# A change to a kernel

A Trainium2 kernel in raw Bass. Each change is traced through the code before it is run; then its result is given, and at the end why.

## The inputs

From the reference program:

~~~python
D_MODEL = 1024
BATCH = 1
SEQ = 256
DEPTH = 1
N_HEADS_DIL = 6
N_HEADS_MOBA = 6
N_HEADS_MEM = 4
N_HEADS_MIX = N_HEADS_DIL + N_HEADS_MOBA + N_HEADS_MEM
HEAD_DIM = D_MODEL // N_HEADS_MIX
W_DIL = N_HEADS_DIL * HEAD_DIM
W_MOBA = N_HEADS_MOBA * HEAD_DIM
W_MEM = N_HEADS_MEM * HEAD_DIM
MIX_WIDTH = W_DIL + W_MOBA + W_MEM
IN_WIDTH = 3 * W_DIL + 3 * W_MOBA + W_MEM
DIL_CONFIGS = ((128, 1), (512, 4), (2048, 16))
BAND_BLOCK = 128
MOBA_BLOCK = 256
MOBA_TOPK = 3
MOBA_QBLOCK = 128
MEM_LEN = 256
PEER_HEADS = 8
PEER_NKEYS = 128
PEER_EXPERTS = PEER_NKEYS * PEER_NKEYS
PEER_TOPK = 16
PEER_DKEY = 256
PEER_CHUNK = 128
RMS_EPS = 1e-6
NEG_INF = -1e30
DEPTH_2 = 2
CHUNK = 64
Q_BLOCK = 128
EPS = 1e-6
HEAD_DIM_2 = 64
FOX_HEADS = 8
FOX_W = FOX_HEADS * HEAD_DIM_2
SB_HEADS = 8
SB_W = SB_HEADS * HEAD_DIM_2
MLA_HEADS = 8
MLA_Q_RANK = 384
MLA_KV_RANK = 256
MLA_NOPE = 64
MLA_ROPE = 32
MLA_V = 64
MLA_W = MLA_HEADS * MLA_V
ROPE_BASE = 10000.0
N_BRANCH = 3
def setup_inputs(seed=0):
    out = dict(first_inputs(seed))
    for name, value in second_inputs(seed + 1).items():
        if name != "x":
            out[name + "_2"] = value
    return out
def setup_inputs(seed=0):
    import zlib
    import numpy as np
    out = dict(_drawn_inputs(seed))
    spreads = {}
    factors = {'qg_dil': 4.753,
     'kg_dil': 4.646,
     'qg_moba': 3.911,
     'kg_moba': 4.167,
     'qg_mem': 4.331,
     'kg_mem': 3.908,
     'g_memtok': 3.229,
     'og_dil': 3.725,
     'og_moba': 3.534,
     'og_mem': 4.26,
     'g_ffn': 2.944,
     'g_mix_2': 2.832,
     'b_ada_2': 5.403,
     'g_mla_q_2': 8.0,
     'w_mla_uq_2': 2.874,
     'g_mla_kv_2': 8.0}
    for name, (base, spread) in spreads.items():
        noise = np.random.default_rng([zlib.crc32(name.encode()), seed]).standard_normal(out[name].shape)
        drawn = base * np.exp(spread * noise) if base else spread * noise
        out[name] = jnp.asarray(drawn.astype(out[name].dtype))
    for name, factor in factors.items():
        out[name] = (out[name] * factor).astype(out[name].dtype)
    return out
~~~

## The kernel

This version passes the check below. Parts that the changes do not touch are left out, as marked.

~~~python
import math
from contextlib import ExitStack
import numpy as np
import concourse.bass as bass
from concourse import mybir
F32 = mybir.dt.float32
F32R = mybir.dt.float32r
U32 = mybir.dt.uint32
I32 = mybir.dt.int32
ALU = mybir.AluOpType
ACT = mybir.ActivationFunctionType
AX_X = mybir.AxisListType.X
P = 128
D = 1024
DC = D // P
S = 256
# ... lines 17 to 21 left out
NLAYER = 2
FT = 22
NKEY = 128
LOWEST = -3.0e38
RING = 6
# ... lines 27 to 32 stand in the diff
S_OUT1 = S_MEM + MEM_K + MEM_V
S_PQ = S_OUT1 + W_OUT1
S_PEER = S_PQ + PEER_Q
S_LAYER = S_PEER + PEER_SLOTS
PEER_HALVES, GATE_HALVES, FFN_HALVES = 2 * PEER_SLOTS, 2 * 24, 6 * FT
L_HALVES = GATE_HALVES + FFN_HALVES
L_F, L_FQK, L_FV, L_KR, L_QL, L_KVL, L_SQK, L_SV, L_UQ, L_UK, L_UV, L_GATE, L_WO, L_OUT, L_FFN, L_SLOTS = (
# ... lines 40 to 47 stand in the diff
N_X, N_MEM, N_GROUP, N_PEER, N_LAYER, L_NORMS = 0, 1, 2, 5, 6, 4
LN_MIX, LN_CQ, LN_CKV, LN_FFN = range(4)
HEADS1, HEADS2, SBH = 16, 16, 8
M_OUT1, L_MIX = 8, 32
C_ONES, C_BONES, C_IDENT, C_TRI, C_CAUS, C_CHNK, C_SB01, C_SBNEG, C_IOTA, C_IOTA16, C_INV, C_KEEP = (
    int(x) for x in np.cumsum([0, 128, 128, 128, 128, 384, 384, 384, 384, 128, 16, 2]))
# ... lines 54 to 98 left out
VL_GMIX, VL_GFFN, VL_GQ, VL_GKV, VL_BADA, VL_BF, VL_COLS = (
    int(x) for x in np.cumsum([0, 8, 8, 3, 2, 48, 1]))
VN = V_LAYER + NLAYER * VL_COLS
def build(nc, stream, consts, early, vecs, x_in, mem_in, keys_in, pos_in, cond_in, sel_in, ada_in, out):
    with ExitStack() as ctx:
        def sb(name, shape, dt=F32):
            return ctx.enter_context(nc.sbuf_tensor(name, shape, dt))
        def sem(name):
            return ctx.enter_context(nc.semaphore(name))
        ring = sb("ring", [P, RING, 1024])
        xT = sb("xT", [P, DC, S])
        uT_at = nc.sbuf_base
        uT = sb("uT", [P, DC, S])
        cst = sb("cst", [P, C_KEEP])
        vec = sb("vec", [P, VN])
        mod = sb("mod", [P, NLAYER, ADA])
        gmod = sb("gmod", [P, NLAYER, 16])
        cond = sb("cond", [P, D])
        cosT = sb("cosT", [P, S])
        sinT = sb("sinT", [P, S])
        sq_at = nc.sbuf_base
        sq = sb("sq", [P, DC, S])
# ... lines 121 to 126 stand in the diff
        roots = sb("roots", [P, 2, 512])
        root, rstd = roots[:, 0, :], roots[:, 1, :]
        act2 = sb("act2", [P, 2, S])
        wgt2 = sb("wgt2", [P, 2, S])
        small = sb("small", [P, 64])
        arena = sb("arena", [P, NKEY * S])
        class Cut:
            def __init__(self):
                self.at = 0
# ... lines 136 to 145 left out
        cut = Cut()
# ... lines 147 to 149 left out
        shared_end = cut.at
        erl = cut(E_COLS)
        memT = cut(DC, S)
        bias = cut(12, 384)
        qk = cut(16, S)
        pairsq = cut(8, 512)
        v_dil = cut(2, 384)
        v_moba = cut(2, 384)
# ... lines 158 to 170 stand in the diff
        bests = cut(2, 8, 16)
        bestp = cut(2, 8, 16)
        pos_a = cut(2, 128)
        pos_b = cut(2, 128)
        posf = cut(2, 2, 128)
        picks = cut(3, 2, 128)
        gsum = cut(2, 8)
# ... lines 178 to 185 stand in the diff
        cut.at = shared_end
        fqk = cut(8, S)
        f_v = cut(2, 512)
# ... lines 189 to 212 left out
        bank = [ctx.enter_context(nc.psum_tensor(f"bank{i}", [P, 512], F32)) for i in range(8)]
        ONES = cst[:, C_ONES:C_ONES + P]
        BONES = cst[:, C_BONES:C_BONES + P]
        IDENT = cst[:, C_IDENT:C_IDENT + P]
        TRI = cst[:, C_TRI:C_TRI + P]
        loaded = [sem(f"slot{i}_loaded") for i in range(RING)]
# ... lines 219 to 231 left out
        tile_full = sem("tile_full")
        tile_out = sem("tile_evicted")
# ... lines 234 to 242 left out
        og_ready = sem("groups_normed")
        mix_full = sem("mix_full")
        mix_taken = sem("mix_taken")
# ... lines 246 to 252 stand in the diff
        half_begun = sem("half_slot_begun")
        hi_ready = sem("high_parts_ready")
        lo_ready = sem("low_parts_ready")
        usplit_ready = sem("normed_parts_ready")
        ada_used = sem("ada_used")
        sel_loaded = sem("head_rows_loaded")
        mod_ready = sem("mod_ready")
        acc_zero = sem("acc_zero")
        a_full = sem("expert_act_full")
        gelu_done = sem("gelu_done")
        w_ready = sem("expert_weight_ready")
        y_step = sem("expert_sum_step")
# ... lines 265 to 288 left out
        block = ctx.enter_context(nc.Block())
# ... lines 290 to 295 left out
        def _(sp):
            sp.dma_start(xT[:, :, :], x_in).then_inc(in_loaded, 16)
            sp.dma_start(cst[:, :], consts).then_inc(in_loaded, 16)
            sp.dma_start(vec[:, :], vecs).then_inc(in_loaded, 16)
            sp.dma_start(memT, mem_in).then_inc(in_loaded, 16)
            sp.dma_start(erl, early).then_inc(in_loaded, 16)
            sp.dma_start(cond[:, :], cond_in).then_inc(in_loaded, 16)
            sp.dma_start(pos_i[:, :], pos_in).then_inc(in_loaded, 16)
            for s in range(RING):
                sp.dma_start(ring[:, s, :], stream[s]).then_inc(loaded[s], 16)
            nfirst = (S_PEER // RING) - 1
            with sp.Fori(1, 1 + nfirst) as it:
                for s in range(RING):
                    sp.wait_ge(slot_begun, it * RING + (s + 2 - RING))
                    sp.dma_start(ring[:, s, :], stream[it * RING + s]).then_inc(loaded[s], 16)
            sp.wait_ge(mix_taken, M_OUT1)
            sp.dma_start(keysT, keys_in).then_inc(keys_loaded, 16)
            with sp.Fori(1 + nfirst, NSLOT // RING) as it:
                for s in range(RING):
                    sp.wait_ge(slot_begun, it * RING + (s + 2 - RING))
                    sp.dma_start(ring[:, s, :], stream[it * RING + s]).then_inc(loaded[s], 16)
            sp.wait_ge(fin_ready, 1)
            sp.dma_start(out, uT[:, :, :]).then_inc(stored, 16)
            sp.wait_ge(stored, 16)
        @block.tensor
        def _(pe):
            def slot(n, uses=0):
                pe.wait_ge(loaded[n % RING], (uses + (n // RING + 1)) * 16)
                return ring[:, n % RING, :]
            def free_bank(t, more=0):
                if not isinstance(more, int) or t >= 2:
                    pe.wait_ge(tile_out, more + (t - 1))
                return bank[t % 2]
            def linear(n, t, src, kc, uses=0, more=0, width=P):
# ... lines 330 to 336 left out
                m.then_inc(tile_full, 1)
                return m
            def tokens_major(n, t, src, kc, per, width, uses=0, more=0):
                for c in range(kc):
                    if c % per == 0:
                        w = slot(n + c // per, uses)
                    if c == 0:
                        pe.wait_ge(tile_out, more + t) if (t or not isinstance(more, int)) else None
# ... lines 345 to 350 left out
                m.then_inc(tile_full, 2)
# ... lines 352 to 356 left out
            def attention(heads, n0, pair0, kind, more=0, pmore=0):
                def c(m, v):
                    return m + v
                def scores(a):
                    pe.wait_ge(score_read, more + max(n0, n0 + a - 1)) if (a >= 2 or not isinstance(more, int)) else None
# ... lines 362 to 412 left out
            for p in range(8):
# ... lines 414 to 416 left out
                pe.matmul(bank[2 + p % 2][:, :], BONES, pairsq[:, p, :], start=True, stop=True).then_inc(psum_ready, 1)
            pe.wait_ge(pnorm_ready, 8)
            pe.wait_ge(tile_out, T_PQ)
            def kind1(a):
                qt, kt, _, _, _, h = heads1[a]
# ... lines 422 to 439 left out
            square_sum(N_PEER, DC)
            pe.wait_ge(u_ready, 3)
            for j in range(PEER_Q):
                linear(S_PQ + j, T_PQ + j, uT, DC)
            pe.wait_ge(keys_loaded, 16)
            pe.wait_ge(tile_out, T_KEYS)
            for j in range(8):
                tt, g0 = j // 4, (j % 4) * 4
                b = free_bank(T_KEYS + j)
                for g in range(4):
                    side, h = (g0 + g) // 8, (g0 + g) % 8
# ... lines 451 to 472 stand in the diff
                    pe.matmul(bank[4 + b][:, :], act2[:, 0, 0:P], cst[:, C_IDENT:C_IDENT + 512],
                              start=True, stop=False, skip_group_check=True)
            def passes(h, before, outs, u, l, **flags):
                pe.wait_ge(lo_ready, before + (h + 1))
                for c in range(4):
                    cc = (h % 2) * 4 + c
                    hi = part_hi[:, h % 4, c * P:(c + 1) * P]
                    lo = part_lo[:, h % 4, c * P:(c + 1) * P]
                    o, first, last = outs(cc)
                    m = pe.matmul(o, hi, u(cc), start=first, stop=False, **flags)
                    if c == 0 and h % 2 == 0:
                        m.then_inc(slot_begun, 1)
                    m = pe.matmul(o, hi, l(cc), start=False, stop=False, **flags)
                    if c == 0:
# ... lines 487 to 518 stand in the diff
                    linear(S_LAYER + n, T_LAYER + t, src, kc, uses, tiles, width)
                square_sum(N_LAYER + LN_MIX, DC, l * L_NORMS)
                pe.wait_ge(u_ready, l * 2 + 4)
                lin(L_F, LT_F, uT, DC, 8)
                for j in range(8):
                    lin(L_FQK + j, LT_FQK + j, uT, DC)
                tokens_major(S_LAYER + L_FV, T_LAYER + LT_FV, uT, DC, 2, 512, uses, tiles)
                for n0, t0, k in ((L_KR, LT_KR, 2), (L_QL, LT_QL, 3), (L_KVL, LT_KVL, 2), (L_SQK, LT_SQK, 8)):
                    for j in range(k):
                        lin(n0 + j, t0 + j, uT, DC)
                tokens_major(S_LAYER + L_SV, T_LAYER + LT_SV, uT, DC, 2, 512, uses, tiles)
# ... lines 530 to 532 left out
                for j in range(8):
# ... lines 534 to 540 left out
                    m.then_inc(tile_full, 1)
                for j in range(4):
# ... lines 543 to 549 left out
                    m.then_inc(tile_full, 1)
                tokens_major(S_LAYER + L_UV, T_LAYER + LT_UV, kvlT, 2, 1, 512, uses, tiles)
                before = l * L_HALVES + PEER_HALVES
                with pe.Fori(0, 24 // RING) as it:
                    pe.wait_ge(usplit_ready, l * 2 + 2)
                    for s in range(RING):
# ... lines 556 to 560 left out
                        m.then_inc(tile_full, 1)
# ... lines 562 to 618 left out
                pe.wait_ge(usplit_ready, l * 2 + 3)
                before = l * L_HALVES + (PEER_HALVES + GATE_HALVES)
# ... lines 621 to 625 left out
                def ffn_up(f, k, more, before):
                    if f >= 2:
                        pe.wait_ge(silu_done, more + (f - 1))
                    ffn_in(k, 2 * (f % 2), before).then_inc(g_full, 1)
                    if f >= 2:
                        pe.wait_ge(h_ready, more + (f - 1))
                    ffn_in(k + 1, 1 + 2 * (f % 2), before).then_inc(up_full, 1)
# ... lines 633 to 641 left out
                pe.wait_ge(acc_zero, l + 2)
# ... lines 643 to 654 left out
        def _(act):
            def evict(t, dst, more=0, func=ACT.Copy, scale=1.0, bias=0.0, width=S, rows=P, cols=None):
                act.wait_ge(tile_full, more + (t + 1))
                src = bank[t % 2][0:rows, 0:width]
                return act.activation(dst, src, func, scale=scale, bias=bias).then_inc(tile_out, 1)
# ... lines 660 to 663 left out
            def attention(fulls, n0, more=0):
# ... lines 665 to 675 left out
                def copy(a):
# ... lines 677 to 680 left out
                    act.activation(pt_sb[:, a % 2, 0:w], bank[4 + a % 2][:, 0:w], ACT.Copy).then_inc(pt_copied, 1)
# ... lines 682 to 687 left out
            act.activation(cond[:, :], cond[:, :], ACT.Silu).then_inc(cond_ready, 1)
# ... lines 689 to 701 left out
            for p in range(8):
# ... lines 703 to 705 left out
                act.activation(root[:, :], bank[2 + p % 2][:, :], ACT.Sqrt, scale=1.0 / HD,
# ... lines 707 to 710 left out
            take_root(N_PEER, D)
            for j in range(PEER_Q):
                evict(T_PQ + j, qry[:, j, :])
# ... lines 714 to 765 stand in the diff
            act.activation(sinT[:, :], tab[:, 1, :], ACT.Sin).then_inc(rope_ready, 1)
            with act.Fori(0, NLAYER) as l:
                tiles = l * L_TILES
                def ev(t, dst, **kw):
                    return evict(T_LAYER + t, dst, tiles, **kw)
# ... lines 771 to 774 left out
                for tt in range(2):
                    ev(LT_FV + tt, f_v[:, tt, :], width=512)
# ... lines 777 to 797 left out
                uses = l * (L_SLOTS // RING)
# ... lines 799 to 820 left out
                def sb_exp(b):
                    act.wait_ge(ex_ready, l * SBH + b + 1)
                    act.activation(e_sb[:, b % 3, :], z_sb[:, b % 3, :], ACT.Exp).then_inc(a_ready, 1)
# ... lines 824 to 829 left out
                def silu(f, more):
# ... lines 831 to 833 left out
                    act.activation(act2[:, f % 2, :], bank[2 * (f % 2)][:, 0:S], ACT.Silu).then_inc(silu_done, 1)
                before = l * L_HALVES + (PEER_HALVES + GATE_HALVES)
                def ffn_high(k, it=0):
                    split_slot(S_LAYER + L_FFN + k, k, uses + it, before + it * 12)
# ... lines 838 to 841 left out
                with act.Fori(0, (FT - 2) // 2) as it:
                    for r in (2, 3):
                        for k in range(3 * r - 1, 3 * r + 2):
                            ffn_high(k, it)
# ... lines 846 to 851 stand in the diff
                v.tensor_tensor(sq[:, 0:chunks, :], src, src, ALU.mult).then_inc(sq_ready, 1)
            def norm(k, src, gain, dst, chunks, more=0, ready=None, shift=None):
                squares(src, chunks)
# ... lines 855 to 857 left out
                for c in range(chunks):
                    m = v.scalar_tensor_tensor(dst[:, c, :], src[:, c, :], gain(c), rstd[:, 0:S], ALU.mult, ALU.mult)
                if shift is not None:
# ... lines 861 to 866 left out
            def attention(heads, n0, pair0, mask, dst, more=0, pmore=0):
# ... lines 868 to 899 left out
                def take(a):
                    v.wait_ge(pv_full, more + n0 + a + 1)
                    v.tensor_copy(dst(a // 2), bank[6 + (a // 2) % 2][:, 0:S]).then_inc(out_taken, 1)
# ... lines 903 to 923 left out
            for p in range(8):
                v.wait_ge(tile_out, 14 if p < 7 else T_MEM + 2)
                pair = qk[:, 2 * p:2 * p + 2, :].rearrange("p a b -> p (a b)")
                v.tensor_tensor(pairsq[:, p, :], pair, pair, ALU.mult).then_inc(psq_ready, 1)
# ... lines 928 to 939 left out
            at = 0
            for g, n in enumerate((3, 3, 2)):
                part = oT[:, at:at + n, :]
# ... lines 943 to 946 left out
            def add_mix(j, more, gate):
                v.wait_ge(mix_full, more + (j + 1))
                jj = j % 8
                if gate is None:
                    return v.tensor_tensor(xT[:, jj, :], bank[4 + j % 2][:, 0:S], xT[:, jj, :], ALU.add)\
                        .then_inc(mix_taken, 1)
                return v.scalar_tensor_tensor(xT[:, jj, :], bank[4 + j % 2][:, 0:S], gate(jj), xT[:, jj, :],
                                              ALU.mult, ALU.add).then_inc(mix_taken, 1)
            for j in range(M_OUT1):
# ... lines 956 to 961 stand in the diff
                v.drain()
                for g in groups:
                    v.max_index(idx(g)[:, 0:8], val(g)[:, 0:8], src(g))
                    v.match_replace(rest(g), val(g)[:, 0:8], src(g), LOWEST)
                v.drain()
                for g in groups:
                    v.max(val(g)[:, 8:16], rest(g))
                v.drain()
                for g in groups:
                    v.max_index(idx(g)[:, 8:16], val(g)[:, 8:16], rest(g))
                v.drain()
            topi_u = topi.bitcast(U32)
# ... lines 974 to 988 stand in the diff
                v.tensor_tensor(bests[:, tt, :, :], bests[:, tt, :, :],
                                gsum[:, tt, :].unsqueeze(2).to_broadcast([P, 8, 16]), ALU.subtract)
                flat = bestp_u[:, tt, :, :].rearrange("p a b -> p (a b)")
                v.tensor_scalar(pos_a.bitcast(U32)[:, tt, :], flat, 4, None, ALU.logical_shift_right)
                v.tensor_scalar(pos_b.bitcast(U32)[:, tt, :], flat, 15, None, ALU.bitwise_and)
                v.drain()
                v.tensor_copy(posf[:, tt, 0, :], pos_a.bitcast(U32)[:, tt, :])
                v.tensor_copy(posf[:, tt, 1, :], pos_b.bitcast(U32)[:, tt, :])
                v.drain()
                eq3 = eq.rearrange("p (k a) -> p k a", a=16)
                eq4 = eq.rearrange("p (h k a) -> p h k a", h=8, a=16)
                for side in range(2):
# ... lines 1001 to 1003 left out
                    v.tensor_tensor(eq4, eq4,
                                    topi_f[:, tt, side * 8:side * 8 + 8, :].unsqueeze(2).to_broadcast([P, 8, 16, 16]),
                                    ALU.mult)
                    v.drain()
                    v.tensor_reduce(picks[:, side, tt, :], eq3, AX_X, ALU.add)
                    v.drain()
            v.drain().then_inc(cand_exp, 1)
            v.wait_ge(gate_exp, 1)
            v.tensor_reduce(gsum.rearrange("p a b -> p (a b)"), bests.rearrange("p a b c -> p (a b) c"), AX_X, ALU.add)
            v.drain()
            v.reciprocal(gsum, gsum)
            v.drain()
# ... lines 1016 to 1041 stand in the diff
                    v.tensor_tensor(part_lo[:, h % 4, :], ring[:, n % RING, (h % 2) * 512:(h % 2 + 1) * 512],
# ... lines 1043 to 1080 stand in the diff
                v.drain()
                for k, (col, gv) in enumerate(((8, VL_GMIX), (32, VL_GFFN))):
                    v.scalar_tensor_tensor(gmod[:, l, 8 * k:8 * k + 8], mod[:, l, col:col + 8], 1.0,
                                           vec[:, vl + gv:vl + gv + 8], ALU.add, ALU.mult)
            v.wait_ge(y_step, NKEY)
            for c in range(DC):
                v.tensor_tensor(xT[:, c, :], bank[4 + c // 2][:, (c % 2) * S:(c % 2 + 1) * S], xT[:, c, :], ALU.add)
# ... lines 1088 to 1115 left out
            with v.Fori(0, NLAYER) as l:
# ... lines 1117 to 1137 left out
                v.tensor_scalar(ncum[0:8, 1, :], ncum[0:8, 0, :], -1.0, None, ALU.mult).then_inc(cum_ready, 1)
                v.wait_ge(rope_ready, 1)
                v.wait_ge(tile_out, l * L_TILES + T_LAYER + LT_KVL + 2)
# ... lines 1141 to 1147 left out
                v.wait_ge(tile_out, l * L_TILES + T_LAYER + LT_UQ + 8)
# ... lines 1149 to 1157 left out
                v.tensor_tensor(u_lo[:, :, :], uT[:, :, :], u_hi[:, :, :], ALU.subtract).then_inc(usplit_ready, 1)
# ... lines 1159 to 1164 left out
                def take_z(b):
# ... lines 1166 to 1169 left out
                    v.tensor_copy(z, bank[2 + b % 2][:, 0:384]).then_inc(z_copied, 1)
                    v.drain()
                    v.scalar_tensor_tensor(e_sb[:, b % 3, :], z, -1.0, z, ALU.mult, ALU.max).then_inc(abs_ready, 1)
# ... lines 1173 to 1182 left out
                def exponent(b):
                    v.wait_ge(c_full, l * SBH + b + 1)
                    z = z_sb[:, b % 3, :]
                    v.tensor_tensor(z, z, bank[4 + b % 2][:, 0:384], ALU.subtract).then_inc(ex_ready, 1)
# ... lines 1187 to 1198 left out
                for br in range(3):
                    for j in range(8):
                        jj = br * 8 + j
                        v.wait_ge(mix_full, l * L_MIX + M_OUT1 + jj + 1)
                        if jj == 0:
                            v.wait_ge(tile_out, l * L_TILES + T_LAYER + L_TILES)
                        dst = merged[:, j, :] if br == 0 else prod[:, 0, :]
                        v.tensor_tensor(dst, bank[4 + jj % 2][:, 0:S], gates[:, jj, :], ALU.mult).then_inc(mix_taken, 1)
# ... lines 1207 to 1217 left out
                v.drain().then_inc(acc_zero, 1)
                v.tensor_copy(u_hi[:, :, :], uT[:, :, :])
                v.drain()
                v.tensor_tensor(u_lo[:, :, :], uT[:, :, :], u_hi[:, :, :], ALU.subtract).then_inc(usplit_ready, 1)
# ... lines 1222 to 1250 left out
def feature_tile(w):
    k, m = w.shape
    return w.reshape(k // P, P, m).transpose(1, 0, 2).reshape(P, -1)
def weight_stream(i):
    out = np.zeros((NSLOT, P, 1024), np.float32)
    at = [0]
    def put(block):
        out[at[0], :, :block.shape[1]] = block
        at[0] += 1
# ... lines 1260 to 1273 left out
    tiles(w[:, :wm])
    chunks(w[:, wm:], 4)
    tiles(i["w_out"][0])
# ... lines 1277 to 1285 stand in the diff
    for l in range(NLAYER):
        w = i["w_in_2"][l]
        fox, f, ql, kvl, kr, sbw, gate = np.split(w, np.cumsum([1536, 8, 384, 256, 32, 1536]), axis=1)
        put(feature_tile(f))
# ... lines 1290 to 1320 left out
def vectors(i):
    out = np.zeros((P, VN), np.float32)
    def put(at, a):
        out[:a.shape[0], at:at + a.shape[1]] = a
    put(V_GMIX, columns(i["g_mix"][0]))
    put(V_GMEM, columns(i["g_memtok"][0]))
    at = V_GQK
    for n, k in (("qg_dil", 3), ("kg_dil", 3), ("qg_moba", 3), ("kg_moba", 3), ("qg_mem", 2), ("kg_mem", 2)):
        put(at, np.tile(i[n][0], (k, 2)).T)
# ... lines 1330 to 1334 left out
    for l in range(NLAYER):
        at = V_LAYER + l * VL_COLS
# ... lines 1337 to 1371 left out
~~~

## The check

Each version is built for the chip and then run in the instruction-level simulator with its race detector on. The run must end, and the outputs must be finite and agree with the reference within bounds. A version can fail by a data race, a semaphore race, a deadlock, NaN or inf, wrong values, a read of memory that it has not written, or a refusal by the build. The simulator fills memory that was never written with NaN and refuses most reads of bytes that still belong to an earlier tile. The race detector takes semaphore waits and drains, with what follows from them, as order. Queue order serves between TensorE's matmuls and transposes, except in the row-tile case below; on another engine it does not order a compute instruction's write after an earlier compute instruction's read, whatever the distance. It also counts as data races, when nothing orders them, two engines on one PSUM bank and 32-partition quadrant, reads included; two matmuls from different row tiles of one tiling mode into one bank and quadrant; and two Pool instructions in which different Q7 cores both read or both write the same 16 partitions, the cores being counted from each operand's start partition. A wait on an engine's compute instruction covers its earlier compute instructions. Most reads of SBUF or PSUM bytes last written under another tensor's name are refused, padding included.

## Change 1, to the kernel above

~~~diff
--- before.py
+++ after.py
@@ -27,6 +27,7 @@
 W_IN_QK, W_IN_V, MEM_K, MEM_V, W_OUT1, PEER_Q = 14, 8, 2, 2, 8, 16
 ADA = 48
 PEER_SLOTS = 2 * NKEY
+AHEAD = 48
 S_QK = 0
 S_V = S_QK + W_IN_QK
 S_MEM = S_V + W_IN_V
@@ -40,8 +41,8 @@
     int(x) for x in np.cumsum([0, 1, 8, 4, 2, 3, 2, 8, 4, 4, 2, 2, 24, 12, 8, 3 * FT]))
 NSLOT = S_LAYER + NLAYER * L_SLOTS
 assert S_LAYER % RING == 0 and L_SLOTS % RING == 0
-T_QK, T_V, T_MEM, T_PQ, T_KEYS, T_TURN, T_LAYER = (
-    int(x) for x in np.cumsum([0, W_IN_QK, 4, 4, PEER_Q, 8, 3]))
+T_QK, T_V, T_MEM, T_PQ, T_KEYS, T_LAYER = (
+    int(x) for x in np.cumsum([0, W_IN_QK, 4, 4, PEER_Q, 8]))
 LT_F, LT_FQK, LT_FV, LT_KR, LT_QL, LT_KVL, LT_SQK, LT_SV, LT_UQ, LT_UK, LT_UV, LT_GATE, L_TILES = (
     int(x) for x in np.cumsum([0, 1, 8, 2, 2, 3, 2, 8, 2, 8, 4, 2, 24]))
 assert L_TILES % 2 == 0
@@ -121,6 +122,7 @@
         u_hi = nc.alloc_sbuf_tensor_at("u_hi", [P, DC, S], F32R, offset=sq_at)
         u_lo = nc.alloc_sbuf_tensor_at("u_lo", [P, DC, S], F32R, offset=uT_at)
         part_hi = sb("part_hi", [P, 4, 512], F32R)
+        lo_at = nc.sbuf_base
         part_lo = sb("part_lo", [P, 4, 512], F32R)
         w_hi = sb("w_hi", [P, 2, S], F32R)
         w_lo = sb("w_lo", [P, 2, S], F32R)
@@ -158,13 +160,19 @@
         v_mem = cut(2, 256)
         oT = cut(8, S)
         cut = Cut()
+        cut.at = AHEAD * S
+        qry_at = cut.at
         qry = cut(16, S)
         keysT = cut(16, 128)
+        query_end = cut.at
+        cut.at = qry_at
+        cand = cut(8, 256)
+        candr = cut(8, 256)
+        eq = cut(2048)
+        assert cut.at <= query_end
+        cut.at = query_end
         simi = cut(2, 16, 128)
-        simr = cut(2, 16, 128)
-        cand = cut(2, 8, 256)
-        candr = cut(2, 8, 256)
-        eq = cut(2048)
+        simr = cut(16, 128)
         topv = cut(2, 16, 16)
         topi_f = cut(2, 16, 16)
         topi = cut(2, 16, 16)
@@ -178,8 +186,8 @@
         search_end = cut.at
         G = arena[:, :].rearrange("p (i t) -> p i t", i=NKEY)
         pickT = roots[:, :, :].rearrange("p a b -> p (a b)")[:, 0:3 * S].rearrange("p (a b) -> p a b", a=3)
-        hot_i = sq[:, 0:4, :].rearrange("p a (b c) -> p (a b) c", b=2)
-        hot_j = sq[:, 4:8, :].rearrange("p a (b c) -> p (a b) c", b=2)
+        hots = nc.alloc_sbuf_tensor_at("one_hots", [P, 2, 8, P], F32, offset=lo_at)
+        hot_i, hot_j = hots[:, 0, :, :], hots[:, 1, :, :]
         ada_w = roots[:, :, :].rearrange("p a b -> p (a b)")
         ada_col = sb("ada_col", [P, 6])
         cut = Cut()
@@ -246,7 +254,11 @@
         cand_exp = sem("cand_shifted")
         gate_exp = sem("gate_exp_done")
         picks_ready = sem("picks_ready")
-        hot_ready = sem("one_hots_ready")
+        hot_ready = sem("row_one_hots_ready")
+        col_ready = sem("column_one_hots_ready")
+        turn_full = sem("picks_turned")
+        turn_out = sem("picks_evicted")
+        pg_scaled = sem("pick_grid_scaled")
         pg_full = sem("pick_grid_full")
         pg_out = sem("pick_grid_evicted")
         ada_loaded = sem("ada_loaded")
@@ -451,22 +463,6 @@
                     m = pe.matmul(b[:, g * P:(g + 1) * P], qry[:, 2 * h + side, tt * P:(tt + 1) * P],
                                   keysT[:, g0 + g, :], start=True, stop=True)
                 m.then_inc(tile_full, 1)
-            pe.wait_ge(picks_ready, 1)
-            for k in range(3):
-                b = free_bank(T_TURN + k)
-                for tt in range(2):
-                    m = pe.transpose(b[:, tt * P:(tt + 1) * P], picks[:, k, tt, :], IDENT)
-                m.then_inc(tile_full, 1)
-            pe.wait_ge(tile_out, T_LAYER)
-            pe.drain().then_inc(pg_full, 2)
-            with pe.Fori(0, S // 8) as it:
-                for q in range(2):
-                    pe.wait_ge(pg_out, it * 2 + (q + 1))
-                    pe.wait_ge(hot_ready, it * 2 + (q + 1))
-                    for t in range(4):
-                        m = pe.matmul(bank[q][:, t * P:(t + 1) * P], hot_j[:, q * 4 + t, :], hot_i[:, q * 4 + t, :],
-                                      start=True, stop=True)
-                    m.then_inc(pg_full, 1)
             def zero_sums():
                 pe.wait_ge(acc_zero, 1)
                 for b in range(4):
@@ -487,32 +483,63 @@
                         m.then_inc(half_begun, 1)
                     m = pe.matmul(o, lo, u(cc), start=False, stop=last, **flags)
                 return m
-            def expert_act(i, k, turns):
+            def expert_act(i, k, turns, slots=12):
                 more = turns * 6
                 if not isinstance(more, int) or i >= 2:
                     pe.wait_ge(gelu_done, more + i)
                 for h in (2 * k, 2 * k + 1):
-                    m = passes(h, turns * 24, lambda c: (bank[i % 2][:, 0:S], c == 0, c == DC - 1),
+                    m = passes(h, turns * (2 * slots), lambda c: (bank[i % 2][:, 0:S], c == 0, c == DC - 1),
                                lambda c: u_hi[:, c, :], lambda c: u_lo[:, c, :])
                 m.then_inc(a_full, 1)
-            def expert_sum(i, k, turns):
-                pe.wait_ge(w_ready, turns * 6 + (i + 1))
+            def expert_sum(i, k, turns, experts=6, slots=12):
+                pe.wait_ge(w_ready, turns * experts + (i + 1))
                 for h in (2 * k, 2 * k + 1):
-                    m = passes(h, turns * 24, lambda c: (bank[4 + c // 2][:, (c % 2) * S:(c % 2 + 1) * S], False, False),
+                    m = passes(h, turns * (2 * slots), lambda c: (bank[4 + c // 2][:, (c % 2) * S:(c % 2 + 1) * S], False, False),
                                lambda c: w_hi[:, i % 2, :], lambda c: w_lo[:, i % 2, :], skip_group_check=True)
                 m.then_inc(y_step, 1)
+            pe.wait_ge(tile_out, T_LAYER)
+            pe.wait_ge(usplit_ready, 1)
+            for i in range(6):
+                expert_act(i, i, 0)
+            with pe.Fori(1, AHEAD // 6 - 1) as it:
+                for r in range(6):
+                    expert_act(r, r, it, 6)
+            for i in range(AHEAD - 6, AHEAD):
+                if i == AHEAD - 2:
+                    pe.wait_ge(picks_ready, 1)
+                    for k in range(3):
+                        for tt in range(2):
+                            m = pe.transpose(bank[2 + k // 2][:, (k % 2) * S + tt * P:(k % 2) * S + (tt + 1) * P],
+                                             picks[:, k, tt, :], IDENT)
+                    m.then_inc(turn_full, 1)
+                expert_act(i, i, 0)
+            pe.wait_ge(turn_out, 1)
+            pe.wait_ge(gelu_done, AHEAD + 1)
+            pe.drain().then_inc(pg_full, 2)
+            with pe.Fori(0, S // 16) as it:
+                for q in range(4):
+                    pe.wait_ge(pg_out, it * 4 + (q + 1))
+                    pe.wait_ge(hot_ready, it * 4 + (q + 1))
+                    pe.wait_ge(col_ready, it * 4 + (q + 1))
+                    for t in range(4):
+                        x = (q % 2) * 4 + t
+                        m = pe.matmul(bank[q][:, t * P:(t + 1) * P], hot_j[:, x, :], hot_i[:, x, :],
+                                      start=True, stop=True)
+                    m.then_inc(pg_full, 1)
             zero_sums()
-            pe.wait_ge(pg_out, S // 4 + 2)
-            pe.wait_ge(usplit_ready, 1)
-            expert_act(0, 0, 0)
-            with pe.Fori(0, (NKEY - 2) // 6) as it:
+            with pe.Fori(0, AHEAD // 12) as it:
+                for r in range(12):
+                    expert_sum(r, AHEAD + r, it, 12, 12)
+            pe.wait_ge(pg_out, S // 4 + 4)
+            expert_act(AHEAD, 2 * AHEAD, 0)
+            with pe.Fori(0, (NKEY - AHEAD - 2) // 6) as it:
                 for r in range(1, 7):
-                    expert_act(r, 2 * r - 1, it)
-                    expert_sum(r - 1, 2 * r, it)
-            i = NKEY - 1
-            expert_act(i, 2 * i - 1, 0)
-            expert_sum(i - 1, 2 * i, 0)
-            expert_sum(i, 2 * i + 1, 0)
+                    expert_act(AHEAD + r, 2 * AHEAD + 2 * r - 1, it)
+                    expert_sum(AHEAD + r - 1, 2 * AHEAD + 2 * r, it)
+            i, k = NKEY - 1, 2 * (NKEY - AHEAD - 1)
+            expert_act(i, 2 * AHEAD + k - 1, 0)
+            expert_sum(i - 1, 2 * AHEAD + k, 0)
+            expert_sum(i, 2 * AHEAD + k + 1, 0)
             with pe.Fori(0, NLAYER) as l:
                 uses, tiles = l * (L_SLOTS // RING), l * L_TILES
                 def lin(n, t, src, kc, width=P):
@@ -714,52 +741,82 @@
             for j in range(8):
                 evict(T_KEYS + j, simi[:, j // 4, (j % 4) * 4:(j % 4) * 4 + 4, :].rearrange("p a b -> p (a b)"),
                       width=512)
-            act.wait_ge(cand_exp, 1)
-            act.activation(bests.rearrange("p a b c -> p (a b c)"), bests.rearrange("p a b c -> p (a b c)"),
-                           ACT.Exp).then_inc(gate_exp, 1)
-            for k in range(3):
-                evict(T_TURN + k, pickT[:, k, :])
-            act.drain().then_inc(pg_out, 2)
-            with act.Fori(0, S // 8) as it:
-                for q in range(2):
-                    act.wait_ge(pg_full, it * 2 + (q + 3))
-                    act.activation(G[:, :, bass.ds(it * 8 + q * 4, 4)],
-                                   bank[q][:, :].rearrange("p (t i) -> p i t", t=4), ACT.Copy).then_inc(pg_out, 1)
-            def gelu(i, more):
+            def gelu(i, more, dst=None):
                 act.wait_ge(a_full, more + (i + 1))
-                if not isinstance(more, int) or i >= 2:
+                if i >= AHEAD + 2:
                     act.wait_ge(w_ready, more + (i - 1))
-                act.activation(act2[:, i % 2, :], bank[i % 2][:, 0:S], ACT.Gelu).then_inc(gelu_done, 1)
+                act.activation(act2[:, i % 2, :] if dst is None else dst, bank[i % 2][:, 0:S], ACT.Gelu)\
+                    .then_inc(gelu_done, 1)
+            def split_half(n, h, uses, before):
+                act.wait_ge(loaded[n % RING], (uses + (n // RING + 1)) * 16)
+                if h >= 4 or not isinstance(before, int):
+                    act.wait_ge(half_begun, before + (h - 2))
+                act.activation(part_hi[:, h % 4, :], ring[:, n % RING, (h % 2) * 512:(h % 2 + 1) * 512],
+                               ACT.Copy).then_inc(hi_ready, 1)
             def split_slot(n, k, uses, before):
-                act.wait_ge(loaded[n % RING], (uses + (n // RING + 1)) * 16)
                 for h in (2 * k, 2 * k + 1):
-                    if h >= 4 or not isinstance(before, int):
-                        act.wait_ge(half_begun, before + (h - 2))
-                    act.activation(part_hi[:, h % 4, :], ring[:, n % RING, (h % 2) * 512:(h % 2 + 1) * 512],
-                                   ACT.Copy).then_inc(hi_ready, 1)
-            def high_parts(k, turns):
-                split_slot(S_PEER + k, k, turns * 2, turns * 24)
+                    split_half(n, h, uses, before)
+            def high_parts(k, turns, slots=12):
+                split_slot(S_PEER + k, k, turns * (slots // RING), turns * (2 * slots))
             act.drain().then_inc(gelu_done, 1)
             high_parts(0, 0)
             high_parts(1, 0)
-            gelu(0, 0)
-            high_parts(2, 0)
-            gelu(1, 0)
-            high_parts(3, 0)
-            def fetch_ada(r, it):
-                act.wait_ge(ada_used, it * 6 + (r + 1))
-                act.dma_start(ada_w, ada_in[it * 6 + r]).then_inc(ada_loaded, 16)
-            with act.Fori(0, NLAYER * ADA // 6) as it:
+            with act.Fori(0, AHEAD // 6 - 1) as it:
                 for r in range(6):
-                    fetch_ada(r, it)
-                    high_parts(2 * r + 4, it)
-                    gelu(2 + r, it * 6)
-                    high_parts(2 * r + 5, it)
-            with act.Fori(NLAYER * ADA // 6, (NKEY - 2) // 6) as it:
+                    high_parts(r + 2, it, 6)
+                    gelu(r, it * 6, G[:, bass.ds(it * 6 + r, 1), :].rearrange("p a b -> p (a b)"))
+            for i in range(AHEAD - 6, AHEAD):
+                if i == AHEAD - 3:
+                    act.wait_ge(cand_exp, 1)
+                    act.activation(bests.rearrange("p a b c -> p (a b c)"), bests.rearrange("p a b c -> p (a b c)"),
+                                   ACT.Exp).then_inc(gate_exp, 1)
+                if i < AHEAD - 1:
+                    high_parts(i + 2, 0)
+                if i == AHEAD - 1:
+                    act.wait_ge(turn_full, 1)
+                    act.activation(pickT[:, 0:2, :].rearrange("p a b -> p (a b)"), bank[2][:, :], ACT.Copy)
+                    act.activation(pickT[:, 2, :], bank[3][:, 0:S], ACT.Copy).then_inc(turn_out, 1)
+                gelu(i, 0, G[:, i, :])
+            act.drain().then_inc(pg_out, 4)
+            with act.Fori(0, S // 16) as it:
+                for q in range(4):
+                    act.wait_ge(pg_scaled, it * 4 + (q + 1))
+                    act.activation(G[:, AHEAD:NKEY, bass.ds(it * 16 + q * 4, 4)],
+                                   bank[q][:, :].rearrange("p (t i) -> p i t", t=4)[:, AHEAD:NKEY, :],
+                                   ACT.Copy).then_inc(pg_out, 1)
+            def fetch_ada(n, more):
+                act.wait_ge(ada_used, more + (n + 1))
+                act.dma_start(ada_w, ada_in[more + n]).then_inc(ada_loaded, 16)
+            high_parts(AHEAD + 1, 0)
+            fetch_ada(0, 0)
+            for k in range(2, 12):
+                high_parts(AHEAD + k, 0)
+                if k % 2:
+                    fetch_ada(k // 2, 0)
+            with act.Fori(1, AHEAD // 12) as it:
+                for k in range(12):
+                    high_parts(AHEAD + k, it)
+                    if k % 2:
+                        fetch_ada(k // 2, it * 6)
+            k0 = 2 * AHEAD
+            high_parts(k0, 0)
+            high_parts(k0 + 1, 0)
+            gelu(AHEAD, 0)
+            high_parts(k0 + 2, 0)
+            gelu(AHEAD + 1, 0)
+            high_parts(k0 + 3, 0)
+            turns = (NLAYER * ADA - AHEAD // 2) // 6
+            with act.Fori(0, turns) as it:
                 for r in range(6):
-                    high_parts(2 * r + 4, it)
-                    gelu(2 + r, it * 6)
-                    high_parts(2 * r + 5, it)
+                    fetch_ada(AHEAD // 2 + r, it * 6)
+                    high_parts(k0 + 2 * r + 4, it)
+                    gelu(AHEAD + 2 + r, it * 6)
+                    high_parts(k0 + 2 * r + 5, it)
+            with act.Fori(turns, (NKEY - AHEAD - 2) // 6) as it:
+                for r in range(6):
+                    high_parts(k0 + 2 * r + 4, it)
+                    gelu(AHEAD + 2 + r, it * 6)
+                    high_parts(k0 + 2 * r + 5, it)
             act.wait_ge(turn_ready, 1)
             act.dma_start(sel[0:8, :], sel_in).then_inc(sel_loaded, 16)
             act.activation(cosT[:, :], tab[:, 0, :], ACT.Sin)
@@ -846,6 +903,26 @@
                         silu(r, l * FT + it * 2)
                 ffn_high(3 * FT - 1)
             take_root(N_LAYER + NLAYER * L_NORMS, D)
+        @block.gpsimd
+        def _(pool):
+            def low_half(n, h, before):
+                pool.wait_ge(hi_ready, before + (h + 1))
+                pool.tensor_tensor(part_lo[:, h % 4, :], ring[:, n % RING, (h % 2) * 512:(h % 2 + 1) * 512],
+                                   part_hi[:, h % 4, :], ALU.subtract).then_inc(lo_ready, 1)
+            with pool.Fori(0, AHEAD // 6) as it:
+                for r in range(6):
+                    for h in (2 * r, 2 * r + 1):
+                        low_half(S_PEER + r, h, it * 12)
+            def column_hots(q, it):
+                pool.wait_ge(pg_full, it * 2 + (q + 1))
+                for t in range(4):
+                    m = pool.tensor_scalar(hot_j[:, q * 4 + t, :], cst[:, C_IOTA:C_IOTA + P],
+                                           pickT[:, 1, bass.ds(it * 8 + q * 4 + t, 1)], None, ALU.is_equal)
+                m.then_inc(col_ready, 1)
+            pool.wait_ge(turn_out, 1)
+            with pool.Fori(0, S // 8) as it:
+                for q in range(2):
+                    column_hots(q, it)
         @block.vector
         def _(v):
             def squares(src, chunks):
@@ -956,6 +1033,11 @@
                 add_mix(j, 0, None)
             v.drain()
             norm(N_PEER, xT[:, :, :], lambda c: vec[:, V_GFFN + c:V_GFFN + c + 1], uT, DC, 0, u_ready)
+            v.memset(act2[:, 0, 0:P], 0.0).then_inc(acc_zero, 1)
+            v.drain()
+            v.tensor_copy(u_hi[:, :, :], uT[:, :, :])
+            v.wait_ge(tile_full, T_KEYS)
+            v.tensor_tensor(u_lo[:, :, :], uT[:, :, :], u_hi[:, :, :], ALU.subtract).then_inc(usplit_ready, 1)
             def top16(groups, width, src, rest, val, idx):
                 for g in groups:
                     v.max(val(g)[:, 0:8], src(g))
@@ -974,15 +1056,16 @@
             bestp_u = bestp.bitcast(U32)
             for tt in range(2):
                 v.wait_ge(tile_out, T_KEYS + 4 * (tt + 1))
-                top16(range(16), 128, lambda g: simi[:, tt, g, :], lambda g: simr[:, tt, g, :],
+                top16(range(16), 128, lambda g: simi[:, tt, g, :], lambda g: simr[:, g, :],
                       lambda g: topv[:, tt, g, :], lambda g: topi_u[:, tt, g, :])
-                cnd = cand[:, tt, :, :].rearrange("p h (a b) -> p h a b", a=16)
+                cnd = cand.rearrange("p h (a b) -> p h a b", a=16)
+                v.wait_ge(tile_out, T_KEYS + 8)
                 v.tensor_tensor(cnd,
                                 topv[:, tt, 0:8, :].unsqueeze(3).to_broadcast([P, 8, 16, 16]),
                                 topv[:, tt, 8:16, :].unsqueeze(2).to_broadcast([P, 8, 16, 16]), ALU.add)
                 v.tensor_copy(topi_f[:, tt, :, :], topi_u[:, tt, :, :])
                 v.drain()
-                top16(range(8), 256, lambda g: cand[:, tt, g, :], lambda g: candr[:, tt, g, :],
+                top16(range(8), 256, lambda g: cand[:, g, :], lambda g: candr[:, g, :],
                       lambda g: bests[:, tt, g, :], lambda g: bestp_u[:, tt, g, :])
                 v.tensor_copy(gsum[:, tt, :], bests[:, tt, :, 0])
                 v.drain()
@@ -1016,26 +1099,32 @@
             v.tensor_tensor(picks[:, 2, :, :].rearrange("p t (h k) -> p (t h) k", h=8), bests.rearrange("p a b c -> p (a b) c"),
                             gsum.rearrange("p a b -> p (a b)").unsqueeze(2).to_broadcast([P, 16, 16]),
                             ALU.mult).then_inc(picks_ready, 1)
-            v.wait_ge(tile_out, T_LAYER)
-            with v.Fori(0, S // 8) as it:
-                for q in range(2):
-                    v.wait_ge(pg_full, it * 2 + (q + 1))
-                    v.tensor_tensor(hot_j[:, q * 4:q * 4 + 4, :],
-                                    cst[:, C_IOTA:C_IOTA + P].unsqueeze(1).to_broadcast([P, 4, P]),
-                                    pickT[:, 1, bass.ds(it * 8 + q * 4, 4)].unsqueeze(2).to_broadcast([P, 4, P]),
-                                    ALU.is_equal)
-                    for t in range(q * 4, q * 4 + 4):
-                        m = v.tensor_scalar(hot_i[:, t, :], cst[:, C_IOTA:C_IOTA + P],
-                                            pickT[:, 0, bass.ds(it * 8 + t, 1)], pickT[:, 2, bass.ds(it * 8 + t, 1)],
-                                            ALU.is_equal, ALU.mult)
-                    m.then_inc(hot_ready, 1)
-            v.wait_ge(pg_out, S // 4 + 2)
-            v.memset(act2[:, 0, 0:P], 0.0).then_inc(acc_zero, 1)
+            def row_hots(q, it):
+                v.wait_ge(pg_full, it * 4 + (q + 1))
+                for t in range(4):
+                    m = v.tensor_scalar(hot_i[:, (q % 2) * 4 + t, :], cst[:, C_IOTA:C_IOTA + P],
+                                        pickT[:, 0, bass.ds(it * 16 + q * 4 + t, 1)],
+                                        pickT[:, 2, bass.ds(it * 16 + q * 4 + t, 1)], ALU.is_equal, ALU.mult)
+                m.then_inc(hot_ready, 1)
+            def scale_grid(q, it):
+                v.wait_ge(pg_full, it * 4 + (q + 3))
+                part = G[:, 0:AHEAD, bass.ds(it * 16 + q * 4, 4)]
+                v.tensor_tensor(part, bank[q][:, :].rearrange("p (t i) -> p i t", t=4)[:, 0:AHEAD, :], part,
+                                ALU.mult).then_inc(pg_scaled, 1)
+            v.wait_ge(turn_out, 1)
+            v.wait_ge(gelu_done, AHEAD + 1)
+            row_hots(0, 0)
+            row_hots(1, 0)
+            with v.Fori(0, S // 16 - 1) as it:
+                for q in range(4):
+                    row_hots(q + 2, it)
+                    scale_grid(q, it)
+            for q in range(4):
+                if q < 2:
+                    row_hots(q + 2, S // 16 - 1)
+                scale_grid(q, S // 16 - 1)
             v.drain().then_inc(ada_used, 1)
             v.wait_ge(cond_ready, 1)
-            v.tensor_copy(u_hi[:, :, :], uT[:, :, :])
-            v.drain()
-            v.tensor_tensor(u_lo[:, :, :], uT[:, :, :], u_hi[:, :, :], ALU.subtract).then_inc(usplit_ready, 1)
             def rest_of_slot(n, k, before):
                 for h in (2 * k, 2 * k + 1):
                     v.wait_ge(hi_ready, before + (h + 1))
@@ -1043,38 +1132,59 @@
                                     part_hi[:, h % 4, :], ALU.subtract).then_inc(lo_ready, 1)
             def low_parts(k, turns):
                 rest_of_slot(S_PEER + k, k, turns * 24)
+            def split_weights(src, i):
+                v.tensor_copy(w_hi[:, i % 2, :], src)
+                v.drain()
+                v.tensor_tensor(w_lo[:, i % 2, :], src, w_hi[:, i % 2, :], ALU.subtract).then_inc(w_ready, 1)
             def weigh(i, more, gi):
                 v.wait_ge(gelu_done, more + (i + 2))
-                if not isinstance(more, int) or i >= 2:
-                    v.wait_ge(y_step, more + (i - 1))
+                v.wait_ge(y_step, more + (i - 1))
                 v.tensor_tensor(wgt2[:, i % 2, :], act2[:, i % 2, :], gi, ALU.mult)
                 v.drain()
-                v.tensor_copy(w_hi[:, i % 2, :], wgt2[:, i % 2, :])
-                v.drain()
-                v.tensor_tensor(w_lo[:, i % 2, :], wgt2[:, i % 2, :], w_hi[:, i % 2, :], ALU.subtract)\
-                    .then_inc(w_ready, 1)
-            low_parts(0, 0)
-            low_parts(1, 0)
-            weigh(0, 0, G[:, 0, :])
-            low_parts(2, 0)
-            low_parts(3, 0)
-            weigh(1, 0, G[:, 1, :])
-            with v.Fori(0, NLAYER * ADA // 6) as it:
+                split_weights(wgt2[:, i % 2, :], i)
+            def weigh_ahead(i, it):
+                if i >= 2 or not isinstance(it, int):
+                    v.wait_ge(y_step, it * 12 + (i - 1))
+                split_weights(G[:, bass.ds(it * 12 + i, 1), :].rearrange("p a b -> p (a b)"), i)
+            def modulation(r, more):
+                v.wait_ge(ada_loaded, more * 16 + (r + 1) * 16)
+                v.tensor_tensor_reduce(ada_w, ada_w, cond[:, :], 1.0, 0.0, ALU.mult, ALU.add,
+                                       ada_col[:, r % 6:r % 6 + 1]).then_inc(ada_used, 1)
+            def keep_modulation(at):
+                v.drain()
+                v.tensor_copy(mod[:, :, :].rearrange("p a b -> p (a b)")[:, bass.ds(at, 6)], ada_col[:, :])
+                v.drain()
+            def sum_ahead(it):
+                for k in range(12):
+                    low_parts(AHEAD + k, it)
+                    weigh_ahead(k, it)
+                    if k % 2:
+                        modulation(k // 2, it * 6)
+                keep_modulation(it * 6)
+            sum_ahead(0)
+            with v.Fori(1, AHEAD // 12) as it:
+                sum_ahead(it)
+            v.wait_ge(pg_out, S // 4 + 4)
+            k0 = 2 * AHEAD
+            low_parts(k0, 0)
+            low_parts(k0 + 1, 0)
+            weigh(AHEAD, 0, G[:, AHEAD, :])
+            low_parts(k0 + 2, 0)
+            low_parts(k0 + 3, 0)
+            weigh(AHEAD + 1, 0, G[:, AHEAD + 1, :])
+            turns = (NLAYER * ADA - AHEAD // 2) // 6
+            with v.Fori(0, turns) as it:
                 for r in range(6):
-                    low_parts(2 * r + 4, it)
-                    v.wait_ge(ada_loaded, it * 96 + (r + 1) * 16)
-                    v.tensor_tensor_reduce(ada_w, ada_w, cond[:, :], 1.0, 0.0, ALU.mult, ALU.add,
-                                           ada_col[:, r:r + 1]).then_inc(ada_used, 1)
-                    low_parts(2 * r + 5, it)
-                    weigh(r + 2, it * 6, G[:, bass.ds(it * 6 + r + 2, 1), :].rearrange("p a b -> p (a b)"))
-                v.drain()
-                v.tensor_copy(mod[:, :, :].rearrange("p a b -> p (a b)")[:, bass.ds(it * 6, 6)], ada_col[:, :])
-                v.drain()
-            with v.Fori(NLAYER * ADA // 6, (NKEY - 2) // 6) as it:
+                    low_parts(k0 + 2 * r + 4, it)
+                    modulation(AHEAD // 2 + r, it * 6)
+                    low_parts(k0 + 2 * r + 5, it)
+                    weigh(AHEAD + r + 2, it * 6, G[:, bass.ds(it * 6 + AHEAD + r + 2, 1), :].rearrange("p a b -> p (a b)"))
+                keep_modulation(it * 6 + AHEAD // 2)
+            with v.Fori(turns, (NKEY - AHEAD - 2) // 6) as it:
                 for r in range(6):
-                    low_parts(2 * r + 4, it)
-                    low_parts(2 * r + 5, it)
-                    weigh(r + 2, it * 6, G[:, bass.ds(it * 6 + r + 2, 1), :].rearrange("p a b -> p (a b)"))
+                    low_parts(k0 + 2 * r + 4, it)
+                    low_parts(k0 + 2 * r + 5, it)
+                    weigh(AHEAD + r + 2, it * 6, G[:, bass.ds(it * 6 + AHEAD + r + 2, 1), :].rearrange("p a b -> p (a b)"))
             for l in range(NLAYER):
                 vl = V_LAYER + l * VL_COLS
                 v.tensor_tensor(mod[:, l, :], mod[:, l, :], vec[:, vl + VL_BADA:vl + VL_BADA + ADA], ALU.add)
@@ -1277,9 +1387,13 @@
     tiles(i["w_peer_q"][0])
     assert at[0] == S_PEER
     u, v = i["peer_u"][0], i["peer_v"][0]
-    for e in range(NKEY):
+    for e in range(AHEAD):
         put(feature_tile(np.ascontiguousarray(u[e * P:(e + 1) * P].T)))
-        if e:
+    for e in range(AHEAD):
+        put(v[e * P:(e + 1) * P])
+    for e in range(AHEAD, NKEY):
+        put(feature_tile(np.ascontiguousarray(u[e * P:(e + 1) * P].T)))
+        if e > AHEAD:
             put(v[(e - 1) * P:e * P])
     put(v[(NKEY - 1) * P:])
     assert at[0] == S_LAYER
~~~

### Trace

Step 1. The hunks in order.
- Constants: AHEAD = 48. T_TURN goes, so T_LAYER falls from 49 to 46.
- `lo_at` marks the start of part_lo. The search buffers move to word 48*256 of the arena, cand/candr/eq overlay qry/keysT, and simr loses its tt axis.
- `hots` is placed at `lo_at` instead of in sq. hot_ready is split with col_ready, and turn_full, turn_out and pg_scaled are new.
- PE: the old turn and grid blocks go. The first 48 expert_act run before the pick grid, transposes go to banks 2 and 3, the grid uses banks 0..3, then come expert_sum by twelves and the old interleaving.
- ACT: early gelus go into G[:, i, :], with grid copies of rows 48..127 and rearranged ada fetches.
- Pool: a new block with low_half and column_hots.
- Vector: the memset of act2 and the u_hi/u_lo split move to just after the norm. The search, row_hots, scale_grid, sum_ahead and the later weighing change.
- Host: the stream order puts 48 u slots, then 48 v slots, then alternates.

Step 2. Does shifting T_LAYER break a bank parity? Printed evict uses `bank[t % 2]` and free_bank `bank[t % 2]`. T_LAYER+LT_FV was 58 and is 55; LT_SV was 75 and is 72. tokens_major already met both parities. The gate lines are left out, so nothing is claimed of them.

Step 3. Space in the arena, in words: qry starts at 12288 and takes 4096, keysT takes 2048, ending at 18432. cand 2048 + candr 2048 + eq 2048 = 6144 ends exactly at query_end. simi 4096 and simr 2048 reach 24576, and the small tables stay far under 32768. Does cand overwrite a qry that PE still reads? `v.wait_ge(tile_out, T_KEYS + 8)` follows the last key eviction, hence all key matmuls. Early G rows 0..47 end at word 12288, below qry.

Step 4. `hots` is 2*8*128 = 2048 words, part_lo is 4*512 = 2048 words: an exact overlay. Pool's low parts end with half 95. PE's `pe.drain().then_inc(pg_full, 2)` comes after expert_act(47), and row_hots and column_hots both wait pg_full >= 1, so PE's part_lo reads are over. Back again, scale_grid's last wait is 15*4+3+3 = 66 = 2+64, so every grid matmul is done before Vector writes part_lo in sum_ahead.

Step 5. The moved split. After the norm, Vector issues:
`v.memset(act2[:, 0, 0:P], 0.0).then_inc(acc_zero, 1)`, `v.drain()`, `v.tensor_copy(u_hi[:, :, :], uT[:, :, :])`, `v.wait_ge(tile_full, T_KEYS)`, `v.tensor_tensor(u_lo[:, :, :], uT[:, :, :], u_hi[:, :, :], ALU.subtract)`.
The wait protects uT from PE's query matmuls: tile_full 38 is the last PEER_Q tile. But does anything order the subtract's read of u_hi after the copy's write of u_hi? The only drain stands before the copy. The removed text had `v.drain()` between the two, and the layer code still has one.
Does the wait imply the copy by another route? tile_full is raised by PE. PE's query tiles follow `pe.wait_ge(u_ready, 3)`, and u_ready comes from the norm, issued before the memset. PE's other waits for those tiles are on loaded slots and on ACT's evictions. None depends on the copy, which raises no semaphore at all. So tile_full can reach 38 with the copy still in flight.
The Trainium skill's page "VectorE: DVE Perf Modes" says consecutive Vector ops without a semaphore can read stale data and that the automatic pipeline flush is no visibility fence. A wait instruction is handled by the sequencer and does not fence the datapath. The read of u_hi is unordered after its write.
The same pair has a second conflict: u_lo sits at uT_at, and the copy reads uT while the subtract writes those bytes. That is a write after an earlier read on Vector, again with no drain between.

Step 6. Is the drain made up for later? usplit_ready on the subtract covers the copy for PE, but this is after the conflict. It closes nothing between the two.

Step 7. Grid counts. PE batch n waits pg_out n+1; ACT's drain gives 4, and batch n-4 done gives 4+(n-3) = n+1. Bank q is read by Vector, then ACT after `act.wait_ge(pg_scaled, ...)`, so never both at once. column_hots batch n waits pg_full n+1, which means matmul batch n-2 is done, matching two hot halves.

Step 8. Deadlock in the early phase. PE stops at i = 46 for picks_ready; ACT at i = 45 waits cand_exp, which Vector raises from the search without needing any expert_act of PE. ACT at i = 46 splits slot 48: half 97 needs half_begun 95, i.e. half 94 in expert_act(47), which needs gelu_done 47, reached by gelu(45). At i = 47 ACT waits turn_full, raised before expert_act(46). It runs on.

Step 9. act2 zeros survive until zero_sums, because early gelus go to G; gelu(48) waits a_full 49, which follows zero_sums. fetch_ada(0) overwrites pickT only after ada_used 1, raised after the last scale_grid, which follows Pool's pickT reads through col_ready and pg_full.

Step 10. Pool operands are all SBUF, start at partition 0, and its waits on hi_ready order the part_hi reads. PE's half_begun chain frees part_lo[h % 4] before ACT raises hi_ready for h.

Step 11. Weighing: the rest holds where printed, but the u_hi copy and the subtract that reads it lack any order, on every schedule, and the race detector would meet this before the grid, sums or layers. The forecast is a data race on u_hi (and on uT's bytes).

Verdict before the run: it fails with a data race (chance of passing: 5 in 100).

### Result

The version failed with a data race.

~~~text
RaceCondition: Single-core race (core 0)
READ(u_hi_49) without proper synchronization with prior op WRITE(u_hi_49) which is DVE instruction #246, but this READ is only synchronized with DVE instructions through #245.
Prior Instruction I-6760 : DVE TensorCopy out=[dt.float32r@u_hi_49_set:[[2048, 128], [1, 2048]]] in=[dt.float32@uT_set:[[2048, 128], [1, 2048]]] 
Current Instruction I-6762 : DVE TensorTensor wait:S[tile_full]>=38 out=[dt.float32r@u_lo_50_set:[[2048, 128], [1, 2048]]] in=[dt.float32@uT_set:[[2048, 128], [1, 2048]], dt.float32r@u_hi_49_set:[[2048, 128], [1, 2048]]] op=AluOpType.subtract  update:S[normed_parts_ready]++1
~~~

## Trying a fix

Step 5 of the trace found this fault: DVE instruction #246 (I-6760) is the `tensor_copy` into `u_hi`, and I-6762 is the subtract behind `tile_full` >= 38, synchronized with DVE only through #245. A drain between the two supplies the order, for `uT`'s bytes under `u_lo` too.

~~~diff
--- before.py
+++ after.py
@@ -1037,4 +1037,5 @@
             v.drain()
             v.tensor_copy(u_hi[:, :, :], uT[:, :, :])
+            v.drain()
             v.wait_ge(tile_full, T_KEYS)
             v.tensor_tensor(u_lo[:, :, :], uT[:, :, :], u_hi[:, :, :], ALU.subtract).then_inc(usplit_ready, 1)
~~~

The drain puts the finished copy before the subtract, so both the read of `u_hi` and the write over `uT` are ordered. It adds no semaphore count and no space, and Vector waits there only for its own earlier work. The risk is a second fault that the early stop hid, in the grid, the Pool low parts, the overlays or the regrouped sums; the printed counts of those parts agree, while several lines are left out. Chance of passing: 77 in 100.

The patched version passed the check.

The run confirms that one drain between the copy and the subtract is enough for this check; the patched version was not run on a chip. The patch cures the fault and keeps the early split. It gives up only what Vector could have issued while the copy was still in flight. Placed after `v.wait_ge(tile_full, T_KEYS)`, still ahead of the subtract, the drain would order the same pair.

## Why change 1 failed

Before the change, a `v.drain()` stood between the copy and the subtract and protected both the value of `u_hi` and the bytes at `uT_at`.

The deciding rule comes from the Trainium skill's page "VectorE: DVE Perf Modes": the automatic flush between Vector operations does not make a same-engine read-after-write safe; stale reads were measured on trn2. Whether any element of this pair would be stale on a chip is not measured.

The trace in hindsight. The trace's forecast was right, by the right cause. Step 5 decided it, and its reading of the pair holds. Its second conflict, on uT's bytes, is not named by the message, and the same restored drain orders it.

Step 2 left the gate lines open, as they are not printed. The pass of the patched version supports the grid counts, banks and overlays of steps 3, 4, 7, 8 and 10 in the simulator; it settles nothing about a chip.

To carry over. When a dependent pair of Vector instructions is moved and its drain is replaced by a wait, check that the awaited semaphore can reach the awaited count only after the first of the pair has completed.
